# A change to a kernel

A Trainium2 kernel in raw Bass. Each change is traced through the code before it is run; then its result is given, and at the end why.

## The inputs

From the reference program:

~~~python
D_MODEL = 1024
BATCH = 1
SEQ = 1024
DEPTH = 1
HEAD_DIM = 64
A_HEADS = 8
A_KV = 2
A_REP = A_HEADS // A_KV
A_WINDOW = 128
A_BLOCK = 128
B_HEADS = 8
B_KV = 2
B_REP = B_HEADS // B_KV
CMP_LEN = 32
CMP_STRIDE = 16
CMP_HIDDEN = 256
SEL_BLOCK = 64
SEL_TOPN = 16
SEL_Q_CHUNK = 64
B_WINDOW = 512
B_WIN_BLOCK = 128
N_BUCKETS = 32
MAX_EXACT = 16
MAX_DIST = 128
TOTAL_HEADS = A_HEADS + B_HEADS
N_GROUPS = 4
EXPERTS_PER_GROUP = 8
N_EXPERTS = N_GROUPS * EXPERTS_PER_GROUP
TOP_K_IN_GROUP = 2
EXPERT_FF = 512
MOE_BLOCK = 128
RMS_EPS = 1e-5
NEG = -1e30
FORCE = 1e9
A_QW = A_HEADS * HEAD_DIM
A_KVW = A_KV * HEAD_DIM
B_QW = B_HEADS * HEAD_DIM
B_KVW = B_KV * HEAD_DIM
IN_SIZES = (A_QW, A_KVW, A_KVW, B_QW, B_KVW, B_KVW, B_KVW, B_KVW, B_KVW, B_KVW, 3 * B_HEADS, 2 * D_MODEL)
IN_COLS = sum(IN_SIZES)
kernel_name = "hybrid_swa_sink_nsa_hier_moe"
_drawn_inputs = setup_inputs
def setup_inputs(seed: int = 0) -> dict:
    key = jax.random.key(seed)
    keys = iter(jax.random.split(key, 24))
    nrm = lambda shape, scale: jax.random.normal(next(keys), shape, jnp.float32) * scale
    L = DEPTH
    return {
        "x": nrm((BATCH, SEQ, D_MODEL), 1.0),
        "rel_bias": nrm((N_BUCKETS, TOTAL_HEADS), 0.5),
        "norm_mix": 1.0 + nrm((L, D_MODEL), 0.1),
        "w_in": nrm((L, D_MODEL, IN_COLS), D_MODEL ** -0.5),
        "a_sinks": nrm((L, A_HEADS), 0.5),
        "cmp_pos_k": nrm((L, CMP_LEN, HEAD_DIM), 0.5),
        "cmp_w1_k": nrm((L, CMP_LEN * HEAD_DIM, CMP_HIDDEN), (CMP_LEN * HEAD_DIM) ** -0.5),
        "cmp_w2_k": nrm((L, CMP_HIDDEN, HEAD_DIM), CMP_HIDDEN ** -0.5),
        "cmp_pos_v": nrm((L, CMP_LEN, HEAD_DIM), 0.5),
        "cmp_w1_v": nrm((L, CMP_LEN * HEAD_DIM, CMP_HIDDEN), (CMP_LEN * HEAD_DIM) ** -0.5),
        "cmp_w2_v": nrm((L, CMP_HIDDEN, HEAD_DIM), CMP_HIDDEN ** -0.5),
        "w_br_a": nrm((L, A_QW, D_MODEL), A_QW ** -0.5),
        "w_br_b": nrm((L, B_QW, D_MODEL), B_QW ** -0.5),
        "w_out": nrm((L, D_MODEL, D_MODEL), D_MODEL ** -0.5),
        "norm_ffn": 1.0 + nrm((L, D_MODEL), 0.1),
        "w_group": nrm((L, D_MODEL, N_GROUPS), D_MODEL ** -0.5),
        "b_group": nrm((L, N_GROUPS), 0.01),
        "w_expert": nrm((L, D_MODEL, N_EXPERTS), D_MODEL ** -0.5),
        "b_expert": nrm((L, N_EXPERTS), 0.01),
        "w1": nrm((L, N_EXPERTS, D_MODEL, EXPERT_FF), D_MODEL ** -0.5),
        "w3": nrm((L, N_EXPERTS, D_MODEL, EXPERT_FF), D_MODEL ** -0.5),
        "w2": nrm((L, N_EXPERTS, EXPERT_FF, D_MODEL), EXPERT_FF ** -0.5),
        "norm_final": 1.0 + nrm((D_MODEL,), 0.1),
    }
def setup_inputs(seed=0):
    import zlib
    import numpy as np
    out = dict(_drawn_inputs(seed))
    spreads = {}
    factors = {'a_sinks': 6.97, 'b_group': 3.968, 'b_expert': 4.384}
    for name, (base, spread) in spreads.items():
        noise = np.random.default_rng([zlib.crc32(name.encode()), seed]).standard_normal(out[name].shape)
        drawn = base * np.exp(spread * noise) if base else spread * noise
        out[name] = __import__('jax').numpy.asarray(drawn.astype(out[name].dtype))
    for name, factor in factors.items():
        out[name] = (out[name] * factor).astype(out[name].dtype)
    return out
~~~

## The kernel

This version passes the check below. Parts that the changes do not touch are left out, as marked.

~~~python
from contextlib import ExitStack
import numpy as np
import concourse.bass as bass
from concourse import mybir
F32 = mybir.dt.float32
BF16 = mybir.dt.bfloat16
I32 = mybir.dt.int32
ALU = mybir.AluOpType
ACT = mybir.ActivationFunctionType
X = mybir.AxisListType.X
P = 128
SEQ = 1024
D = 1024
DH = 64
# ... lines 15 to 17 left out
NE = 32
NG = 4
EPG = NE // NG
# ... lines 21 to 28 stand in the diff
SC = DH ** -0.5
GELU_C = 0.7978845608028654
# ... lines 31 to 56 left out
def build(nc, t, out):
# ... lines 58 to 62 left out
    def scratch(name, shape, dt=F32):
        return nc.dram_tensor(name, shape, dt, kind="Internal").ap()
# ... lines 65 to 71 stand in the diff
    BA = sb("BA", [P, 25600])
    def wa(a, b, pat=None, /, **kw):
        v = WA[:, a:b]
        return v.rearrange(pat, **kw) if pat else v
    def ba(a, b, pat=None, /, **kw):
        v = BA[:, a:b]
        return v.rearrange(pat, **kw) if pat else v
# ... lines 79 to 83 left out
    no_row = wa(20480, 20992).bitcast(I32)
# ... lines 85 to 103 left out
    mT = ba(8192, 16384, "p (t k n) -> p t k n", t=TT, k=KT)
# ... lines 105 to 109 left out
    ident = sb("ident", [P, P])
    tri = sb("tri", [P, P], BF16)
    ones = sb("ones", [P, P], BF16)
    winmask = sb("winmask", [P, P], BF16)
# ... lines 114 to 135 left out
    starts_i = sb("starts_i", [P, NE + 1], I32)
    ids = sb("ids", [P, 4], I32)
    PS = ctx.enter_context(nc.psum_tensor("PS", [P, 8, 512], F32))
    names = """small_in gT_in x_in0 x_in1 x_in2 x_in3 x_in4 x_in5 x_in6 x_in7 const_ready std_done xs_ready xT_ps hnT_done
        w_in0 w_in1 w_in2 w_in3 w_in4 w_in5 vg_in w1_in0 w1_in1 proj_ps proj_act proj_dve
        kz_zero bias_ps bias_vec bias_out bias_in dve_step pool_step xblk_done hid_ps gelu_act gelu_dve cmp_ps cmp_done
# ... lines 142 to 149 stand in the diff
    w_in_k = w_in.rearrange("(k p) n -> p k n", p=P)
    blocks = [("kc", BKC, BKC + 64), ("vc", BVC, BVC + 64)]
# ... lines 152 to 185 left out
    NS = len(slots)
    def slot(s):
# ... lines 188 to 193 stand in the diff
    for n, u in enumerate(units):
        spent += unit_cost(u)
# ... lines 196 to 201 left out
                tile_done_at.setdefault(n, []).append(step_no // KT - 1)
        steps_at.append(here)
# ... lines 204 to 218 stand in the diff
    fjunk = wa(16384, 17408)
    slot_at = [(wa, 0), (wa, 12288), (ba, 12288)]
    W1 = [at(o, o + 4096, "p (k n) -> p k n", k=KT) for at, o in slot_at]
    W3 = [at(o + 4096, o + 8192, "p (k n) -> p k n", k=KT) for at, o in slot_at]
    W2 = [at(o + 8192, o + 12288, "p (k n) -> p k n", k=4) for at, o in slot_at]
    NW = len(slot_at)
# ... lines 225 to 235 left out
    next_row = small[:, 84:116]
    slot_f = small[:, 116:132].rearrange("p (t c) -> p t c", c=2)
# ... lines 238 to 241 left out
    entry = small[:, 368:496].bitcast(I32).rearrange("p (t n) -> p t n", t=TT)
    slotx_i = small[:, 496:512].bitcast(I32).rearrange("p (t c) -> p t c", c=2)
    cnt_i = ba(5312, 5344).bitcast(I32)
    nblk_i = ba(5344, 5376).bitcast(I32)
    starts_f = ba(5376, 5376 + NE + 1)
    base32 = ba(5440, 5472)
    moved = ba(5472, 5488)
    reach, far, block_row, number = ba(5504, 5536), ba(5536, 5537), ba(5537, 5538), ba(5538, 5539)
    block_row_i = BA[0:1, 5540:5540 + P].bitcast(I32)
# ... lines 251 to 265 stand in the diff
    junk2 = ba(24576, 25600)
    wdiag = ba(24576, 25600, "p (j c n) -> p j c n", j=TT // 2, c=2)
# ... lines 268 to 274 stand in the diff
            src = t[name].rearrange(order, p=P)[bass.ds(e, 1)].rearrange("e p k n -> (e p) k n")
            sp.dma_start(dst[par][:, :, :], src).then_inc(S[f"we{3 * par + j}"], 16)
    def summed(i):
        return fin_h[:, i, :] if i % 2 else PS[:, i:i + 2, :].rearrange("p a n -> p (a n)")
    def store_out(sp, i):
        sp.wait_ge(S["comb_done"], i + 1)
# ... lines 281 to 325 left out
    def _(sp):
# ... lines 327 to 367 left out
        sp.wait_ge(S["kz_zero"], 1)
        ids_z = ids_d.rearrange("r n -> (r n)").rearrange("(p a n) -> p a n", p=P, n=128)
        rows_z = rows_d.rearrange("r n -> (r n)").rearrange("(p a n) -> p a n", p=P, n=512)
        sp.dma_start(ids_z, no_row[:, 0:128].unsqueeze(1).to_broadcast([P, NE + 1, 128])) \
            .then_inc(S["zero_done"], 16)
        for n in range(NGT):
            dt, j, hf = n // 4, n // 2 % 2, n % 2
            sp.wait_ge(S["gate_act"], n + 1)
            sp.dma_start(gates_d[dt, :, j, 512 * hf:512 * hf + 512], gst[:, n % 2, :]).then_inc(S[f"gst{n % 2}"], 16)
# ... lines 377 to 383 stand in the diff
        for b in range(2):
            sp.wait_ge(S[f"gst{b}"], 16 * NGT // 2)
        for dt in range(KT):
# ... lines 387 to 390 left out
            for j in range(2):
                for g in range(2):
                    sp.dma_start(wbr[DH * g:DH * g + DH, b, 4 * j:4 * j + 4, :],
                                 wbr_d[j][g, :, :, P * dt:P * dt + P]).then_inc(S[f"m_in{b}"], 16)
            sp.dma_start(gin[:, b, :, :], gates_d[dt]).then_inc(S[f"m_in{b}"], 16)
            if dt == 2:
                sp.wait_ge(S["t_done"], len(groups))
# ... lines 398 to 407 stand in the diff
            if i >= 2:
# ... lines 409 to 419 left out
        sp.dma_start(h2_d[SEQ - P:SEQ, :], h2[:, (TT - 1) % 2, :]).then_inc(S[f"h2_st{(TT - 1) % 2}"], 16)
# ... lines 421 to 425 left out
        load_expert(sp, 2, 2, rows_first=True)
        sp.wait_ge(S["routed"], 1)
        def reload(e, par):
            used = sp.value_load(starts_i[0:1, bass.ds(e - NW + 1, 1)], min_val=1, max_val=MAXB)
# ... lines 430 to 435 left out
        sp.wait_ge(S["y_ps"], sp.value_load(starts_i[0:1, NE - 2:NE - 1], min_val=1, max_val=MAXB))
        for i in range(TT):
            sp.dma_start(fin_h[:, i, :], h2_d[P * i:P * i + P, :]).then_inc(S[f"fin_in{i}"], 16)
        sp.dma_start(gfin[:, :], t["norm_final"].partition_broadcast(P)).then_inc(S["gfin_in"], 16)
# ... lines 440 to 444 left out
    def _(pe):
# ... lines 446 to 449 left out
        def turn_tokens(i):
# ... lines 451 to 456 left out
            mm.then_inc(S["xT_ps"], 1)
# ... lines 458 to 511 left out
        def scores(u):
# ... lines 513 to 528 left out
            if br == "A":
                for g in range(2):
                    rows = slice(DH * g, DH * g + DH)
# ... lines 532 to 537 left out
            else:
                w = 1 if br == "S" else 2
                for a in range(0, n, 512):
                    e = min(n, a + 512)
                    for g in range(2):
                        rows, bank = slice(DH * g, DH * g + DH), 2 * ((u + g) % 2) + a // 512
# ... lines 544 to 562 left out
        def values(i, br):
# ... lines 564 to 574 left out
            else:
                bank, w = 7, "ASW".index(br)
# ... lines 577 to 582 left out
        def gate_step(step):
# ... lines 584 to 592 left out
            if k == KT - 1:
                mm.then_inc(S["gate_in"], 1)
# ... lines 595 to 635 left out
        def router(i):
            pe.wait_ge(S["h2T_done"], i + 1)
            if i == 0:
                pe.wait_ge(S["wr_ready"], 1)
# ... lines 640 to 646 left out
        def rank(i):
            pe.wait_ge(S["assigned"], i + 1)
# ... lines 649 to 651 left out
            pe.matmul(PS[:, 7, NE:2 * NE], ones[:, :], assign[:, NE * i:NE * i + NE], start=True, stop=True) \
                .then_inc(S["route_ps"], 1)
# ... lines 654 to 658 left out
        for i in range(TT):
# ... lines 660 to 668 left out
                router(i - 1)
# ... lines 670 to 679 stand in the diff
        pe.wait_ge(S["h2_done"], TT - 1)
# ... lines 681 to 687 left out
        keep_busy(24)
# ... lines 689 to 705 stand in the diff
        pe.wait_ge(S["x_blk"], 16)
        turn_rows()
# ... lines 708 to 747 stand in the diff
            i = 2 * j
            pe.wait_ge(S[f"fin_in{i}"], 16)
            for n in range(2):
                cols = slice(512 * n, 512 * n + 512)
                pe.matmul(PS[:, 2 * j + n, :], ident[:, :], fin_h[:, i, cols], start=True, stop=False)
# ... lines 753 to 757 left out
            mm.then_inc(S["fin_ps"], 1)
    @block.scalar
    def _(act):
        act.dma_start(gT[:, :], t["norm_mix"].rearrange("(k p) -> p k", p=P), allow_slow_non_contiguous=True) \
            .then_inc(S["gT_in"], 16)
        act.wait_ge(S["eps_ready"], 1)
        nc.scalar.activation(esk[:, 0, 0:1], eps_t[:, :], ACT.Sqrt)
        for i in range(TT):
            act.wait_ge(S[f"x_in{i}"], 16)
            nc.scalar.activation(xsq, xt[i], ACT.Square, accum_out=stat[:, 0, i:i + 1]).then_inc(S["act_step"], 1)
            act.wait_ge(S["act_step"], i + 1)
            nc.scalar.activation(stat[:, 1, i:i + 1], stat[:, 0, i:i + 1], ACT.Sqrt, bias=eps_t[:, :],
                                 scale=1.0 / D).then_inc(S["std_done"], 1)
        for j, (name, c, h) in enumerate(jobs):
# ... lines 772 to 776 left out
            if j in (15, 23):
                w = 0 if j == 15 else 1
                act.wait_ge(S["gelu_arg"], w + 1)
                nc.scalar.activation(gel[:, 1, :], gel[:, 0, :], ACT.Tanh, scale=GELU_C).then_inc(S["gelu_act"], 1)
            if j == 23:
                act.wait_ge(S["proj_act"], 12)
                act.wait_ge(S["proj_dve"], 6)
                nc.scalar.activation(gates[:, :, :], gates[:, :, :], ACT.Tanh, scale=0.5).then_inc(S["tanh_gates"], 1)
# ... lines 785 to 810 left out
        def gate_tiles(n):
            for m in tile_done_at.get(n, ()):
                act.wait_ge(S["gate_in"], m + 1)
                if m >= 2:
                    act.wait_ge(S[f"gst{m % 2}"], 16 * (m // 2))
                nc.scalar.activation(gst[:, m % 2, :], PS[:, 6, :], ACT.Tanh, scale=0.5).then_inc(S["gate_act"], 1)
# ... lines 817 to 820 left out
        def move_output(i, br):
# ... lines 822 to 824 left out
            nc.scalar.copy(dst, PS[:, 7, :].rearrange("p (r t) -> p r t", r=REP)).then_inc(S["o_evac"], 1)
# ... lines 826 to 840 left out
        for i in range(TT + 1):
            if i >= 1:
# ... lines 843 to 846 left out
                nc.scalar.copy(h2T[:, m % 2, :, :].rearrange("p (a k) n -> p a (k n)", a=2), PS[:, 4:6, :]) \
                    .then_inc(S["h2T_done"], 1)
            if i < TT:
                act.wait_ge(S["h2_done"], i + 1)
                nc.scalar.activation(junk2[:, :], h2[:, i % 2, :], ACT.Square,
                                     accum_out=stat[:, 0, i:i + 1]).then_inc(S["act_step"], 1)
                act.wait_ge(S["act_step"], TT + i + 1)
# ... lines 854 to 885 stand in the diff
                act.wait_ge(S["comb_sum"], i // 2 + 1)
            else:
                act.wait_ge(S["fin_ps"], i // 2 + 1)
            nc.scalar.activation(fjunk[:, :], summed(i), ACT.Square,
                                 accum_out=stat[:, 0, i:i + 1]).then_inc(S["act_step"], 1)
            act.wait_ge(S["act_step"], 2 * TT + i + 1)
            nc.scalar.activation(stat[:, 1, i:i + 1], stat[:, 0, i:i + 1], ACT.Sqrt, bias=eps_t[:, :],
                                 scale=1.0 / D).then_inc(S["comb_std"], 1)
    @block.vector
    def _(dve):
        steps = [0]
        def step(ins):
            steps[0] += 1
            ins.then_inc(S["dve_step"], 1)
            dve.wait_ge(S["dve_step"], steps[0])
        dve.wait_ge(S["gT_in"], 16)
        def scale_tokens(i):
            dve.wait_ge(S["std_done"], i + 1)
            step(dve.reciprocal(stat[:, 2, i:i + 1], stat[:, 1, i:i + 1]))
            if i >= 2:
                dve.wait_ge(S["xT_ps"], i - 1)
            dve.tensor_scalar(xs[:, i % 2, :], xt[i], stat[:, 2, i:i + 1], None, ALU.mult).then_inc(S["xs_ready"], 1)
        def take_tokens(m):
            dve.wait_ge(S["xT_ps"], m + 1)
# ... lines 910 to 922 left out
        def blocks_plus_pos(w):
            b = c2[:, w, 0, 0:1]
            src = bass.AP(b.tensor, b.offset, [list(b.ap[0]), [2, 16], [SEQ, 2], [16, NB]])
            dve.tensor_tensor(xblk[:, :, :, :], src, pos[:, w, :].unsqueeze(2).unsqueeze(3).to_broadcast([P, 16, 2, NB]),
                              ALU.add).then_inc(S["xblk_done"], 1)
        for j, (name, c, h) in enumerate(jobs):
# ... lines 929 to 937 left out
            if j == 5:
                dve.tensor_scalar(nsink[:, :, :], sinks[:, :, :], -1.0, None, ALU.mult).then_inc(S["nsink_done"], 1)
                dve.wait_ge(S["bias_ps"], 1)
                for w in range(2):
                    dve.tensor_tensor(tab_vec[:, w, :], PS[0:8, 4 + w, 0:RV], hmask[:, w, :], ALU.add).then_inc(S["bias_vec"], 1)
# ... lines 943 to 946 left out
            if j in (15, 23):
# ... lines 948 to 953 left out
                dve.tensor_tensor(gel[:, 0, :], gel[:, 0, :], gel[:, 2, :], ALU.mult).then_inc(S["gelu_arg"], 1)
# ... lines 955 to 957 left out
            if j == 21:
                dve.wait_ge(S["cmp_ps"], 1)
                dve.wait_ge(S["kz_zero"], 1)
# ... lines 961 to 963 left out
            if j == 27:
                dve.wait_ge(S["tanh_gates"], 1)
# ... lines 966 to 973 left out
        def front(n):
# ... lines 975 to 977 left out
            if br == "A":
# ... lines 979 to 983 left out
                dve.tensor_tensor(esk[:, v, :], ngm[:, v, :], sinks[:, :, h], ALU.add).then_inc(S["front"], 1)
# ... lines 985 to 1039 left out
        for pi in range(2 * KT):
# ... lines 1041 to 1049 left out
            dve.tensor_tensor(dst, tmp[:, m, 0, :].rearrange("p (t n) -> p t n", n=P),
                              tmp[:, m, 1, :].rearrange("p (t n) -> p t n", n=P), ALU.add).then_inc(S["merge_dve"], 1)
# ... lines 1052 to 1060 left out
        def choose(m):
# ... lines 1062 to 1070 left out
            dve.tensor_tensor(assign[:, NE * m:NE * m + NE], onehot[:, m, 0, :], onehot[:, m, 1, :], ALU.add) \
                .then_inc(S["assigned"], 1)
            step(dve.tensor_tensor(hit[:, m:m + 1], onehot[:, m, 0, 0:1], onehot[:, m, 1, 0:1], ALU.add))
        def place(m):
            dve.wait_ge(S["route_ps"], m + 1)
            step(dve.tensor_tensor(row32, next_row, PS[:, 7, 0:NE], ALU.add))
            dve.tensor_scalar(sel[:, m, :], sel_no, row32[:, 0:1], hit[:, m:m + 1], ALU.is_equal, ALU.mult) \
                .then_inc(S["sel_done"], 1)
            step(dve.tensor_tensor(next_row, next_row, PS[:, 7, NE:2 * NE], ALU.add))
# ... lines 1080 to 1086 stand in the diff
        dve.wait_ge(S["wr_ready"], 1)
        dve.wait_ge(S["tables"], 1)
        for i in range(TT + 1):
# ... lines 1090 to 1094 left out
            if i < TT:
# ... lines 1096 to 1102 left out
                dve.scalar_tensor_tensor(h2[:, i % 2, :], src, 0.5, xr[:, i % 2, :], ALU.mult, ALU.add) \
# ... lines 1104 to 1106 left out
                step(dve.reciprocal(stat[:, 2, i:i + 1], stat[:, 1, i:i + 1]))
                dve.scalar_tensor_tensor(mT[:, i, :, :], h2[:, i % 2, :].rearrange("p (n k) -> p k n", k=KT),
# ... lines 1109 to 1123 stand in the diff
            dst = starts_f[:, 1:NE + 1] if k == 4 else sums[1 - k % 2][:, 16:48]
# ... lines 1125 to 1132 stand in the diff
        step(dve.scalar_tensor_tensor(reach, starts_f[:, 0:NE], number, reach, ALU.is_le, ALU.mult))
        step(dve.tensor_reduce(far, reach, X, ALU.max))
        dve.scalar_tensor_tensor(block_row, number, float(SLOTS), far, ALU.mult, ALU.add).then_inc(S["row_col"], 1)
        dve.wait_ge(S["row_ps"], 1)
        dve.tensor_copy(block_row_i, PS[0:1, 6, 0:P]).then_inc(S["row_tab"], 1)
        step(dve.scalar_tensor_tensor(base32, starts_f[:, 0:NE], float(SLOTS), first_row, ALU.mult, ALU.subtract))
# ... lines 1139 to 1141 left out
        dve.tensor_tensor(slots_i[:, :, :].rearrange("p c t -> p t c"), moved.rearrange("p (t c) -> p t c", c=2), slot_f,
                          ALU.add).then_inc(S["slots_done"], 1)
        dve.wait_ge(S["route_exp"], 1)
        step(dve.tensor_reduce(G8[6], G4[4][:, :, :], X, ALU.add))
        step(dve.scalar_tensor_tensor(G8[7], G8[5], 1.0, G8[6], ALU.add, ALU.mult))
        step(dve.reciprocal(tokw[:, 0, :], G8[7]))
        step(dve.tensor_tensor(tokw[:, 1, :], tokw[:, 0, :], G8[5], ALU.mult))
        for j in range(TT // 2):
# ... lines 1150 to 1169 stand in the diff
                return
            dve.wait_ge(S[f"fin_in{i}"], 16)
            dve.wait_ge(S[f"g_in{i}"], 32)
            step(dve.scalar_tensor_tensor(fin_h[:, i, :], fin_y[:, i, 0, :], tokw[:, 0, i:i + 1], fin_h[:, i, :],
                                          ALU.mult, ALU.add))
            dve.scalar_tensor_tensor(fin_h[:, i, :], fin_y[:, i, 1, :], tokw[:, 1, i:i + 1], fin_h[:, i, :],
                                     ALU.mult, ALU.add).then_inc(S["comb_sum"], 1)
        for n in range(TT + 1):
# ... lines 1178 to 1182 left out
            dve.wait_ge(S["comb_std"], i + 1)
            step(dve.reciprocal(stat[:, 2, i:i + 1], stat[:, 1, i:i + 1]))
            dve.scalar_tensor_tensor(fin_h[:, i, :], summed(i), stat[:, 2, i:i + 1], gfin[:, :],
                                     ALU.mult, ALU.mult).then_inc(S["comb_done"], 1)
    @block.gpsimd
    def _(pool):
        steps = [0]
        def step(ins):
            steps[0] += 1
            ins.then_inc(S["pool_step"], 1)
            pool.wait_ge(S["pool_step"], steps[0])
        g = nc.gpsimd
        g.memset(eps_t[:, :], EPS).then_inc(S["eps_ready"], 1)
# ... lines 1196 to 1201 left out
        step(g.affine_select(out=ident[:, :], in_=ident[:, :], compare_op=ALU.not_equal, fill=1.0, base=0,
                             pattern=[[-1, P]], channel_multiplier=1))
        pool.sem_inc(S["const_ready"], 1)
        for dst, src in SMALL:
# ... lines 1206 to 1212 stand in the diff
        step(g.affine_select(out=winmask[:, :], in_=winmask[:, :], compare_op=ALU.is_gt, fill=8 * NEG, base=0,
                        pattern=[[1, P]], channel_multiplier=-1))
        step(g.affine_select(out=rowok[:, :], in_=rowok[:, :], compare_op=ALU.is_ge, fill=0.0, base=-31,
                        pattern=[[0, 1]], channel_multiplier=1))
        g.affine_select(out=cmpmask[:, :, :], in_=cmpmask[:, :, :], compare_op=ALU.is_ge, fill=8 * NEG, base=-31,
                        pattern=[[P, TT], [-16, 64]], channel_multiplier=1).then_inc(S["masks_ready"], 1)
# ... lines 1219 to 1235 left out
        pool.dma_start(gff_k, t["norm_ffn"].rearrange("(k p) -> p k", p=P),
                       allow_slow_non_contiguous=True).then_inc(S["wr_in"], 16)
        pool.dma_start(wr[:, :, 0:NG], t["w_group"].rearrange("(k p) n -> p k n", p=P)).then_inc(S["wr_in"], 16)
        pool.dma_start(wr[:, :, NG:NG + NE], t["w_expert"].rearrange("(k p) n -> p k n", p=P)).then_inc(S["wr_in"], 16)
        pool.dma_start(rbias[:, 0:NG], t["b_group"].partition_broadcast(P)).then_inc(S["wr_in"], 16)
        pool.dma_start(rbias[:, NG:NG + NE], t["b_expert"].partition_broadcast(P)).then_inc(S["wr_in"], 16)
        step(g.iota(rev4, [[-1, NG]], base=NG, channel_multiplier=0, allow_small_or_imprecise_dtypes=True))
# ... lines 1243 to 1256 stand in the diff
            .then_inc(S["wr_ready"], 1)
        def scatter_ids(i):
            pool.wait_ge(S["slotx_done"], i + 1)
            for c in range(2):
                g.indirect_dma_start(ids_d[:, :], bass.IndirectOffsetOnAxis(ap=slotx_i[:, i, c:c + 1], axis=0),
                                     entry[:, i, :], None).then_inc(S["scattered"], 16)
        pool.wait_ge(S["zero_done"], 16 * (ZPARTS + 1))
        for i in range(TT - 2):
            scatter_ids(i)
# ... lines 1266 to 1298 stand in the diff
            for c in range(2):
                g.indirect_dma_start(fin_y[:, i, c, :], None, rows_d[0:MAXB * SLOTS, :],
                                     bass.IndirectOffsetOnAxis(ap=slots_i[:, c, i:i + 1], axis=0)).then_inc(S[f"g_in{i}"], 16)
# ... lines 1302 to 1312 left out
    arrays.update(bucket_hot=hot, distance_mask=mask)
# ... lines 1314 to 1321 left out
~~~

## The check

Each version is built for the chip and then run in the instruction-level simulator with its race detector on. The run must end, and the outputs must be finite and agree with the reference within bounds. A version can fail by a data race, a semaphore race, a deadlock, NaN or inf, wrong values, a read of memory that it has not written, or a refusal by the build. The simulator fills memory that was never written with NaN and refuses most reads of bytes that still belong to an earlier tile.

## Change 1, to the kernel above

~~~diff
--- before.py
+++ after.py
@@ -21,8 +21,9 @@
 FF = 512
 TT = SEQ // P
 KT = D // P
-SLOTS = 64
-MAXB = NE + 2 * SEQ // SLOTS
+SLOTS = 32
+MAXB = 2 * NE + 2 * SEQ // SLOTS - 2
+FIRST = 2 * SLOTS
 ENTRY = 16
 EPS = 1e-5
 NEG = -1e30
@@ -65,7 +66,7 @@
     rvec_d = scratch("rvec_d", (16, P, RV))
     h2_d = scratch("h2_d", (SEQ, D))
     rows_d = scratch("rows_d", (MAXB * SLOTS, D))
-    hn_d = scratch("hn_d", (2 * SEQ, D // 2))
+    hn_d = scratch("hn_d", (SEQ, D))
     ids_d = scratch("ids_d", ((NE + 1) * SEQ, ENTRY), I32)
     gates_d = scratch("gates_d", (KT, P, 2, SEQ))
     WA = sb("WA", [P, 24576])
@@ -142,8 +143,8 @@
         s_ready front exp_done back scaled t_done evac_act evac_dve pv_done o_evac
         m_in0 m_in1 merge_ps gate_act merge_dve wout_in gff_in xr_in0 xr_in1 out_ps h2_done h2_std
         hn2_done h2T_ps h2T_done log_ps log_done zero_done routed scattered hn_st ids_in rows_due row_col row_ps row_tab ids_held slotx_done slots_done wr_in
-        we0 we1 we2 we3 we4 we5 we6 we7 we8 x_blk x_tr xT_evac mm1 mm3 tanh_done hid_done hT_ps hT_done y_ps y_evac y_st
-        g_in0 g_in1 fin_in0 fin_in1 fin_in2 fin_in3 fin_in4 fin_in5 fin_in6 fin_in7 g_in2 g_in3 g_in4 g_in5 g_in6 g_in7 comb_std comb_done out_st0 out_st1 act_step h2_st0 h2_st1 gate_in gw_in0 gw_in1 gst0 gst1 hu_done loop_left gelu_arg tanh_gates nsink_done comb_sum gfin_in assigned wdiag_done fin_ps eps_ready wr_ready sel_done first_ps first_ids marks_done second_ps second_ids route_arg route_exp route_ps masks_ready tables y_free""".split()
+        we0 we1 we2 we3 we4 we5 we6 we7 we8 x_blk x_tr xT_evac mm13 tanh_done hid_done hT_ps hT_done y_ps y_evac y_st
+        g_in0 g_in1 fin_in0 fin_in1 fin_in2 fin_in3 fin_in4 fin_in5 fin_in6 fin_in7 g_in2 g_in3 g_in4 g_in5 g_in6 g_in7 comb_std comb_done out_st0 out_st1 act_step h2_st0 h2_st1 gate_in gw_in0 gw_in1 gst0 gst1 hu_done loop_left gelu_arg tanh_gates nsink_done comb_sum gfin_in assigned wdiag_done fin_ps eps_ready wr_ready sel_done first_ps first_ids rows_asked route_arg route_exp route_ps masks_ready tables y_free""".split()
     S = {n: sem(n) for n in names}
     block = ctx.enter_context(nc.Block())
     w_in = t["w_in"]
@@ -188,6 +189,7 @@
         return slots[s] if 0 <= s < NS else []
     NGT = 4 * KT
     ZPARTS = 8
+    ZROWS = MAXB * SLOTS * D // (512 * P)
     steps_at, tile_done_at = [], {}
     whole = sum(unit_cost(u) for u in units[:-4])
     spent, step_no = 0.0, 0
@@ -204,15 +206,15 @@
     assert step_no == NGT * KT
     def groups_before(n, parity):
         return (n + 1 - parity) // 2
-    xin = ba(8192, 8704)
-    xT = ba(9216, 9728, "p (k n) -> p k n", k=KT)
-    xT_out = xT.rearrange("p (h c) n -> p c h n", h=2)
-    xT_ps = PS[:, 7, :].rearrange("p (c h n) -> p c h n", c=4, h=2)
-    th = ba(9728, 9984)
-    hu = ba(9984, 10240)
-    hv = ba(10240, 10496)
-    hT = ba(10496, 10752, "p (j n) -> p j n", j=2)
-    ysb = ba(10752, 11264)
+    xin = BA[0:SLOTS, 8192:9216]
+    xT = ba(9216, 9472, "p (k n) -> p k n", k=KT)
+    xT_ps = PS[:, 7, 0:KT * SLOTS].rearrange("p (k n) -> p k n", k=KT)
+    th = BA[0:FIRST, 9728:9984]
+    hu = BA[FIRST:2 * FIRST, 9984:10240]
+    hv = BA[0:FIRST, 10240:10496]
+    hT = ba(10496, 10624, "p (j n) -> p j n", j=2)
+    hT_ps = PS[:, 2, 0:2 * FIRST].rearrange("p (j n) -> p j n", j=2)
+    ysb = BA[0:SLOTS, 10752:11776]
     fin_h = ba(12288, 20480, "p (t n) -> p t n", t=TT)
     fin_y = wa(0, 16384, "p (t k n) -> p t k n", t=TT, k=2)
     gfin = ba(20480, 21504)
@@ -251,15 +253,12 @@
     spread = ba(640, 1152, "p (j n) -> p j n", n=NE)
     assign = sb("assign", [P, 2 * P], BF16)
     gates_flat = gates[:, :, :].rearrange("p t n -> p (t n)")
-    sel_no = gates_flat[:, 0:SLOTS]
+    sel_no = gates_flat[:, 0:FIRST]
     hit = gates_flat[:, 64:72]
     gff_k = gates_flat[:, 72:80]
-    tok_f = gates_flat[:, 80:112].rearrange("p (h m c) -> p h m c", h=2, c=2)
-    tok = winmask[:, 0:32].rearrange("p (h m c) -> p h m c", h=2, c=2)
+    tok_f = gates_flat[:, 80:96].rearrange("p (m c) -> p m c", c=2)
+    tok = winmask[:, 0:16].rearrange("p (m c) -> p m c", c=2)
     sel = cmpmask[:, :, :]
-    mark = BA[:, 5760:6272].bitcast(BF16).rearrange("p (m c n) -> p m c n", m=TT, c=2)
-    place1 = ba(5700, 5716, "p (m c) -> p m c", c=2)
-    row1 = ba(5720, 5721)
     sums = [gates_flat[:, 96:144], gates_flat[:, 144:192]]
     wr = ba(23552, 24320, "p (k n) -> p k n", k=KT)
     rbias = ba(24320, 24356)
@@ -268,7 +267,7 @@
     def load_expert(sp, e, par, used=None, rows_first=False):
         for j, (name, dst, k) in enumerate((("w1", W1, KT), ("w3", W3, KT), ("w2", W2, 4))):
             if used is not None:
-                sp.wait_ge(S[("mm1", "mm3", "y_ps")[j]], used)
+                sp.wait_ge(S[("mm13", "mm13", "y_ps")[j]], used)
             if rows_first and j == 1:
                 sp.wait_ge(S["x_blk"], 16)
             order = "e (k p) n -> e p k n" if name == "w2" else "e (p k) n -> e p k n"
@@ -377,7 +376,7 @@
             if hf == 1 and n // 2 + 2 < 2 * KT:
                 gate_weights(n // 2 + 2)
             if n < ZPARTS:
-                a, e = MAXB * n // ZPARTS, MAXB * (n + 1) // ZPARTS
+                a, e = ZROWS * n // ZPARTS, ZROWS * (n + 1) // ZPARTS
                 sp.dma_start(rows_z[:, a:e, :], no_row.bitcast(F32).unsqueeze(1).to_broadcast([P, e - a, 512])) \
                     .then_inc(S["zero_done"], 16)
         wbr_d = [t[n].rearrange("(g r d) n -> g d r n", g=2, r=REP) for n in ("w_br_a", "w_br_b")]
@@ -398,10 +397,9 @@
                 sp.wait_ge(S["pv_done"], len(pv_order))
                 sp.dma_start(wout[:, :, :], t["w_out"].rearrange("(k p) n -> p k n", p=P)).then_inc(S["wout_in"], 16)
                 sp.dma_start(gff, t["norm_ffn"].partition_broadcast(P)).then_inc(S["gff_in"], 16)
-        hn_rows = hn_d.rearrange("(t h) n -> t (h n)", h=2)
         def store_normed(i):
             sp.wait_ge(S["hn2_done"], i + 1)
-            sp.dma_start(hn_rows[P * i:P * i + P, :], mT[:, i, :, :].rearrange("p k n -> p (k n)")) \
+            sp.dma_start(hn_d[P * i:P * i + P, :], mT[:, i, :, :].rearrange("p k n -> p (k n)")) \
                 .then_inc(S["hn_st"], 16)
         sp.wait_ge(S["merge_ps"], 2 * KT)
         for i in range(TT):
@@ -670,10 +668,8 @@
             project(i, 1, range(KT // 2, KT)).then_inc(S["out_ps"], 1)
         def first_rows(m):
             pe.wait_ge(S["sel_done"], m + 1)
-            for h in range(2):
-                mm = pe.matmul(PS[DH * h:DH * h + DH, 0, 0:2], sel[:, m, :], tok[:, h, m, :],
-                               start=(m == 0), stop=(m == TT - 1), skip_group_check=True)
-            return mm
+            return pe.matmul(PS[0:FIRST, 0, 0:2], sel[:, m, :], tok[:, m, :],
+                             start=(m == 0), stop=(m == TT - 1), skip_group_check=True)
         def keep_busy(count):
             for _ in range(count):
                 pe.transpose(PS[:, 1, 0:P], ident[:, :], ident[:, :])
@@ -689,17 +685,10 @@
         rank(TT - 1)
         first_rows(TT - 1).then_inc(S["first_ps"], 1)
         pe.wait_ge(S["h2_done"], TT)
-        pe.wait_ge(S["marks_done"], 1)
-        for m in range(TT):
-            for c in range(2):
-                for h in range(2):
-                    mm = pe.matmul(PS[DH * h:DH * h + DH, 2, 0:2], mark[:, m, c, :], tok[:, h, m, :],
-                                   start=(m == 0 and c == 0), stop=(m == TT - 1 and c == 1), skip_group_check=True)
-        mm.then_inc(S["second_ps"], 1)
         keep_busy(10)
         def turn_rows():
-            for c in range(4):
-                mm = pe.transpose(PS[:, 7, P * c:P * c + P], xin[:, P * c:P * c + P], ident[:, :])
+            for k in range(KT):
+                mm = pe.transpose(xT_ps[:, k, :], xin[:, P * k:P * k + P], ident[0:SLOTS, 0:SLOTS])
             mm.then_inc(S["x_tr"], 1)
         pe.sem_inc(S["x_tr"], 1)
         pe.wait_ge(S["slotx_done"], TT)
@@ -708,40 +697,54 @@
         pe.wait_ge(S["row_col"], 1)
         pe.transpose(PS[0:1, 6, 0:P], block_row, ident[:, :]).then_inc(S["row_ps"], 1)
         pe.wait_ge(S["routed"], 1)
-        def expert(e, nth, par):
-            lo = pe.value_load(starts_i[0:1, bass.ds(e, 1)], min_val=0, max_val=MAXB)
-            hi = pe.value_load(starts_i[0:1, bass.ds(e + 1, 1)], min_val=1, max_val=MAXB)
-            landed = pe.snap(nth * 16)
-            with pe.Fori(lo, hi) as b:
-                rows_in = pe.snap(b * 16 + 32)
-                pe.wait_ge(S["xT_evac"], b + 1)
-                for bank, w in ((0, W1), (1, W3)):
-                    pe.wait_ge(S[f"we{3 * par + bank}"], landed)
-                    for k in range(KT):
-                        for h in range(2):
-                            mm = pe.matmul(PS[DH * h:DH * h + DH, bank, 0:256], xT[:, k, :],
-                                           w[par][:, k, 256 * h:256 * h + 256], start=(k == 0), stop=(k == KT - 1))
-                    mm.then_inc(S["mm1" if bank == 0 else "mm3"], 1)
-                halves = [pe.snap(b * 2 + 1), pe.snap(b * 2 + 2)]
-                pe.wait_ge(S["x_blk"], rows_in)
-                turn_rows()
-                for j in range(2):
-                    pe.wait_ge(S["hid_done"], halves[j])
-                    pe.transpose(PS[:, 2 + 2 * j, 0:P], hv[:, P * j:P * j + P], ident[:, :]).then_inc(S["hT_ps"], 1)
-                pe.wait_ge(S[f"we{3 * par + 2}"], landed)
-                for j in range(2):
-                    pe.wait_ge(S["hT_done"], halves[j])
-                    for h in range(2):
-                        for n in range(2):
-                            mm = pe.matmul(PS[DH * n:DH * n + DH, 3, :], hT[:, j, SLOTS * h:SLOTS * h + SLOTS],
-                                           W2[par][:, 2 * h + j, 512 * n:512 * n + 512],
-                                           start=(j == 0 and h == 0), stop=(j == 1 and h == 1))
-                mm.then_inc(S["y_ps"], 1)
-        with pe.Fori(0, NE // NW) as e3:
+        def hidden_sums(b, par, landed):
+            pe.wait_ge(S["xT_evac"], pe.snap(b + 1))
+            for n in range(2):
+                pe.wait_ge(S[f"we{3 * par + n}"], landed)
+            for k in range(KT):
+                for q in range(4):
+                    w = (W1, W3)[q // 2][par]
+                    mm = pe.matmul(PS[SLOTS * q:SLOTS * q + SLOTS, 0, 0:256], xT[:, k, :],
+                                   w[:, k, 256 * (q % 2):256 * (q % 2) + 256], start=(k == 0), stop=(k == KT - 1))
+            mm.then_inc(S["mm13"], 1)
+            pe.wait_ge(S["x_blk"], pe.snap(b * 16 + 32))
+            turn_rows()
+        def put_out(n_done, par, landed):
+            pe.wait_ge(S["hT_done"], n_done)
+            pe.wait_ge(S["y_evac"], n_done)
+            pe.wait_ge(S[f"we{3 * par + 2}"], landed)
+            for j in range(2):
+                for h in range(2):
+                    for n in range(4):
+                        mm = pe.matmul(PS[SLOTS * n:SLOTS * n + SLOTS, 3, 0:256], hT[:, j, SLOTS * h:SLOTS * h + SLOTS],
+                                       W2[par][:, 2 * h + j, 256 * n:256 * n + 256],
+                                       start=(j == 0 and h == 0), stop=(j == 1 and h == 1))
+            mm.then_inc(S["y_ps"], 1)
+        def turn_hidden(b):
+            pe.wait_ge(S["hid_done"], pe.snap(b + 1))
+            for j in range(2):
+                mm = pe.transpose(hT_ps[:, j, :], hv[:, P * j:P * j + P], ident[0:FIRST, 0:FIRST])
+            mm.then_inc(S["hT_ps"], 1)
+        def expert(e, par, landed, landed_before):
+            lo = pe.value_load(starts_i[0:1, bass.ds(e, 1)], min_val=0, max_val=MAXB - 2)
+            hi = pe.value_load(starts_i[0:1, bass.ds(e + 1, 1)], min_val=2, max_val=MAXB)
+            hidden_sums(lo, par, landed)
+            if landed_before is not None:
+                put_out(lo, (par - 1) % NW, landed_before)
+            turn_hidden(lo)
+            with pe.Fori(lo + 1, hi) as b:
+                hidden_sums(b, par, landed)
+                put_out(b, par, landed)
+                turn_hidden(b)
+        for e in range(NW):
+            expert(e, e, 16, None if e == 0 else 16)
+        with pe.Fori(1, NE // NW) as e3:
             for par in range(NW):
-                expert(e3 * NW + par, e3 + 1, par)
+                expert(e3 * NW + par, par, pe.snap(e3 * 16 + 16), pe.snap(e3 * 16 if par == 0 else e3 * 16 + 16))
         for e in range(NE - NE % NW, NE):
-            expert(e, e // NW + 1, e % NW)
+            expert(e, e % NW, 16 * (e // NW + 1), 16 * ((e - 1) // NW + 1))
+        total = pe.value_load(starts_i[0:1, NE:NE + 1], min_val=2 * NE, max_val=MAXB)
+        put_out(total, (NE - 1) % NW, 16 * ((NE - 1) // NW + 1))
         pe.wait_ge(S["loop_left"], 1)
         pe.wait_ge(S["wdiag_done"], TT)
         for j in range(TT // 2):
@@ -854,32 +857,35 @@
                 nc.scalar.activation(stat[:, 1, i:i + 1], stat[:, 0, i:i + 1], ACT.Sqrt, bias=eps_t[:, :],
                                      scale=1.0 / D).then_inc(S["h2_std"], 1)
         act.wait_ge(S["x_tr"], 2)
-        nc.scalar.copy(xT_out, xT_ps).then_inc(S["xT_evac"], 1)
+        nc.scalar.copy(xT, xT_ps).then_inc(S["xT_evac"], 1)
         act.wait_ge(S["route_arg"], 1)
         nc.scalar.activation(G4[4][:, :, :], G4[3][:, :, :], ACT.Exp)
         nc.scalar.activation(G8[5][:, :], G8[4][:, :], ACT.Exp).then_inc(S["route_exp"], 1)
         act.wait_ge(S["routed"], 1)
-        total = act.value_load(starts_i[0:1, NE:NE + 1], min_val=NE, max_val=MAXB)
+        total = act.value_load(starts_i[0:1, NE:NE + 1], min_val=2 * NE, max_val=MAXB)
+        act.sem_inc(S["y_evac"], 1)
         def gate_and_rows(b):
-            act.wait_ge(S["mm1"], b + 1)
-            nc.scalar.activation(th[:, :], PS[:, 0, 0:256], ACT.Tanh, scale=0.5).then_inc(S["tanh_done"], 1)
+            act.wait_ge(S["mm13"], b + 1)
+            nc.scalar.activation(th, PS[0:FIRST, 0, 0:256], ACT.Tanh, scale=0.5).then_inc(S["tanh_done"], 1)
             act.wait_ge(S["x_tr"], b + 3)
-            act.wait_ge(S["mm3"], b + 1)
-            nc.scalar.copy(xT_out, xT_ps).then_inc(S["xT_evac"], 1)
+            nc.scalar.copy(xT, xT_ps).then_inc(S["xT_evac"], 1)
         def put_rows(b):
             act.wait_ge(S["y_ps"], b + 1)
-            nc.scalar.copy(ysb[:, :], PS[:, 3, :]).then_inc(S["y_evac"], 1)
-            act.wait_ge(S["y_evac"], b + 1)
-            for n in range(2):
-                act.dma_start(rows_d[bass.ds(b * SLOTS, SLOTS), 512 * n:512 * n + 512],
-                              ysb[DH * n:DH * n + DH, :]).then_inc(S["y_st"], 16)
+            for n in range(4):
+                y = nc.scalar.copy(ysb[:, 256 * n:256 * n + 256], PS[SLOTS * n:SLOTS * n + SLOTS, 3, 0:256])
+            y.then_inc(S["y_evac"], 1)
+            act.wait_ge(S["y_evac"], b + 2)
+            act.dma_start(rows_d[bass.ds(b * SLOTS, SLOTS), :], ysb).then_inc(S["y_st"], 16)
         gate_and_rows(0)
+        gate_and_rows(1)
         put_rows(0)
-        with act.Fori(1, total) as b:
+        with act.Fori(2, total) as b:
             gate_and_rows(b)
-            act.wait_ge(S["y_st"], act.snap(b * 32))
-            put_rows(b)
-        act.wait_ge(S["y_st"], act.snap(total * 32))
+            act.wait_ge(S["y_st"], act.snap(b * 16 - 16))
+            put_rows(act.snap(b - 1))
+        act.wait_ge(S["y_st"], act.snap(total * 16 - 16))
+        put_rows(act.snap(total - 1))
+        act.wait_ge(S["y_st"], act.snap(total * 16))
         act.sem_inc(S["loop_left"], 1)
         for i in range(TT):
             if i % 2:
@@ -1080,7 +1086,10 @@
             step(dve.tensor_tensor(pick, onehot[:, m, :, :], row32.unsqueeze(1).to_broadcast([P, 2, NE]), ALU.mult))
             if m == TT - 1:
                 dve.wait_ge(S["first_ps"], 1)
-                dve.tensor_scalar(ids[:, 2:3], PS[:, 0, 0:1], PS[:, 0, 1:2], None, ALU.add).then_inc(S["first_ids"], 1)
+                for n in range(2):
+                    rows = slice(SLOTS * n, SLOTS * n + SLOTS)
+                    dve.tensor_scalar(ids[0:SLOTS, 2 + n:3 + n], PS[rows, 0, 0:1], PS[rows, 0, 1:2], None, ALU.add) \
+                        .then_inc(S["first_ids"], 1)
             step(dve.tensor_reduce(slot_f[:, m, :], pick, X, ALU.add))
             dve.tensor_copy(slotx_i[:, m, :], slot_f[:, m, :]).then_inc(S["slotx_done"], 1)
         dve.wait_ge(S["gff_in"], 16)
@@ -1109,15 +1118,10 @@
                                          stat[:, 2, i:i + 1], gff.rearrange("p (n k) -> p k n", k=KT),
                                          ALU.mult, ALU.mult).then_inc(S["hn2_done"], 1)
         place(TT - 1)
-        step(dve.tensor_scalar(row1, next_row[:, 0:1], float(SLOTS), float(SEQ - SLOTS), ALU.is_le, ALU.mult))
-        step(dve.tensor_scalar(place1, slot_f, row1[:, 0:1], float(SLOTS), ALU.subtract, ALU.subtract))
-        dve.tensor_tensor(mark.rearrange("p m c n -> p (m c) n"),
-                          place1.rearrange("p m c -> p (m c)").unsqueeze(2).to_broadcast([P, 2 * TT, SLOTS]),
-                          sel_no.unsqueeze(1).to_broadcast([P, 2 * TT, SLOTS]), ALU.is_equal).then_inc(S["marks_done"], 1)
         dve.wait_ge(S["tables"], 2)
         step(dve.scalar_tensor_tensor(cnt_i, next_row, float(SLOTS - 1), first_row, ALU.add, ALU.subtract))
-        step(dve.tensor_scalar(nblk_i, cnt_i, 6, None, ALU.arith_shift_right))
-        step(dve.tensor_scalar(sums[0][:, 16:48], nblk_i, 1, None, ALU.max))
+        step(dve.tensor_scalar(nblk_i, cnt_i, 5, None, ALU.arith_shift_right))
+        step(dve.tensor_scalar(sums[0][:, 16:48], nblk_i, 2, None, ALU.max))
         step(dve.memset(starts_f[:, 0:1], 0.0))
         for k in range(5):
             src, far_by = sums[k % 2], 2 ** k
@@ -1125,8 +1129,6 @@
             step(dve.tensor_tensor(dst, src[:, 16:48], src[:, 16 - far_by:48 - far_by], ALU.add))
         step(dve.tensor_copy(starts_i[:, :], starts_f[:, :]))
         dve.sem_inc(S["routed"], 1)
-        dve.wait_ge(S["second_ps"], 1)
-        dve.tensor_scalar(ids[:, 3:4], PS[:, 2, 0:1], PS[:, 2, 1:2], None, ALU.add).then_inc(S["second_ids"], 1)
         step(dve.tensor_tensor(G4[3][:, :, :], lgs[:, :, 0:NG], top[:, 0, :].unsqueeze(2).to_broadcast([P, TT, NG]), ALU.subtract))
         dve.tensor_tensor(G8[4], top[:, 2, :], top[:, 1, :], ALU.subtract).then_inc(S["route_arg"], 1)
         step(dve.scalar_tensor_tensor(reach, starts_f[:, 0:NE], -float(SLOTS), first_row, ALU.mult, ALU.add))
@@ -1150,20 +1152,16 @@
             for c in range(2):
                 dve.tensor_scalar(wdiag[:, j, c, :], ident[:, :], tokw[:, c, 2 * j:2 * j + 1], None, ALU.mult) \
                     .then_inc(S["wdiag_done"], 1)
-        total = dve.value_load(starts_i[0:1, NE:NE + 1], min_val=NE, max_val=MAXB)
+        total = dve.value_load(starts_i[0:1, NE:NE + 1], min_val=2 * NE, max_val=MAXB)
         with dve.Fori(0, total) as b:
+            dve.wait_ge(S["mm13"], b + 1)
             dve.wait_ge(S["tanh_done"], b + 1)
-            dve.scalar_tensor_tensor(hu[:, :], th[:, :], 1.0, PS[:, 0, 0:256], ALU.add, ALU.mult).then_inc(S["hu_done"], 1)
+            dve.scalar_tensor_tensor(hu, th, 1.0, PS[0:FIRST, 0, 0:256], ALU.add, ALU.mult).then_inc(S["hu_done"], 1)
             dve.wait_ge(S["hu_done"], b + 1)
-            dve.wait_ge(S["mm3"], b + 1)
-            halves = [dve.snap(b * 2 + 1), dve.snap(b * 2 + 2)]
-            for j in range(2):
-                part = slice(P * j, P * j + P)
-                dve.scalar_tensor_tensor(hv[:, part], hu[:, part], 0.5, PS[:, 1, part], ALU.mult, ALU.mult) \
-                    .then_inc(S["hid_done"], 1)
-            for j in range(2):
-                dve.wait_ge(S["hT_ps"], halves[j])
-                dve.tensor_copy(hT[:, j, :], PS[:, 2 + 2 * j, 0:P]).then_inc(S["hT_done"], 1)
+            dve.scalar_tensor_tensor(hv, hu, 0.5, PS[FIRST:2 * FIRST, 0, 0:256], ALU.mult, ALU.mult) \
+                .then_inc(S["hid_done"], 1)
+            dve.wait_ge(S["hT_ps"], b + 1)
+            dve.tensor_copy(hT, hT_ps).then_inc(S["hT_done"], 1)
         dve.wait_ge(S["gfin_in"], 16)
         def add_rows(i):
             if i % 2 == 0:
@@ -1206,7 +1204,7 @@
             pool.dma_start(dst, src, allow_slow_non_contiguous=True).then_inc(S["small_in"], 16)
         step(g.memset(kcz[:, :], 0.0))
         step(g.memset(vcz[:, :], 0.0))
-        g.memset(no_row, 2 * SEQ).then_inc(S["kz_zero"], 1)
+        g.memset(no_row, SEQ).then_inc(S["kz_zero"], 1)
         pool.wait_ge(S["kz_zero"], 1)
         step(g.affine_select(out=tri[:, :], in_=tri[:, :], compare_op=ALU.is_gt, fill=0.0, base=0,
                         pattern=[[1, P]], channel_multiplier=-1))
@@ -1243,14 +1241,13 @@
         step(g.iota(rev32, [[-1, NE]], base=NE, channel_multiplier=0, allow_small_or_imprecise_dtypes=True))
         step(g.iota(first_row, [[SEQ, NE]], base=0, channel_multiplier=0, allow_small_or_imprecise_dtypes=True))
         step(g.iota(next_row, [[SEQ, NE]], base=0, channel_multiplier=0, allow_small_or_imprecise_dtypes=True))
-        step(g.iota(sel_no, [[1, SLOTS]], base=0, channel_multiplier=0, allow_small_or_imprecise_dtypes=True))
-        step(g.iota(tok_f[:, :, :, 0], [[1, 2], [0, TT]], base=0, channel_multiplier=2, allow_small_or_imprecise_dtypes=True))
-        step(g.iota(tok_f[:, :, :, 1], [[0, 2], [2 * P, TT]], base=0, channel_multiplier=0,
-                    allow_small_or_imprecise_dtypes=True))
+        step(g.iota(sel_no, [[1, FIRST]], base=0, channel_multiplier=0, allow_small_or_imprecise_dtypes=True))
+        step(g.iota(tok_f[:, :, 0], [[0, TT]], base=0, channel_multiplier=1, allow_small_or_imprecise_dtypes=True))
+        step(g.iota(tok_f[:, :, 1], [[P, TT]], base=0, channel_multiplier=0, allow_small_or_imprecise_dtypes=True))
         step(g.tensor_copy(tok, tok_f))
         for buf in sums:
             step(g.memset(buf[:, 0:16], 0.0))
-        g.iota(entry, [[2 * P, TT], [1, ENTRY]], base=0, channel_multiplier=2).then_inc(S["tables"], 1)
+        g.iota(entry, [[P, TT], [0, ENTRY]], base=0, channel_multiplier=1).then_inc(S["tables"], 1)
         pool.wait_ge(S["tables"], 1)
         pool.wait_ge(S["wr_in"], 80)
         g.tensor_tensor(wr[:, :, 0:NG + NE], wr[:, :, 0:NG + NE], gff_k.unsqueeze(2).to_broadcast([P, KT, NG + NE]), ALU.mult) \
@@ -1266,33 +1263,34 @@
         pool.wait_ge(S["out_ps"], TT)
         g.iota(number, [[0, 1]], base=0, channel_multiplier=1, allow_small_or_imprecise_dtypes=True).then_inc(S["tables"], 1)
         scatter_ids(TT - 2)
-        pool.wait_ge(S["first_ids"], 1)
+        pool.wait_ge(S["first_ids"], 2)
         pool.wait_ge(S["hn_st"], 16 * TT)
-        g.indirect_dma_start(xin[:, :], None, hn_d[:, :], bass.IndirectOffsetOnAxis(ap=ids[:, 2:3], axis=0)) \
+        g.indirect_dma_start(xin, None, hn_d[:, :], bass.IndirectOffsetOnAxis(ap=ids[0:SLOTS, 2:3], axis=0)) \
             .then_inc(S["x_blk"], 16)
         scatter_ids(TT - 1)
-        pool.wait_ge(S["second_ids"], 1)
         pool.wait_ge(S["x_tr"], 2)
-        g.indirect_dma_start(xin[:, :], None, hn_d[:, :], bass.IndirectOffsetOnAxis(ap=ids[:, 3:4], axis=0)) \
+        g.indirect_dma_start(xin, None, hn_d[:, :], bass.IndirectOffsetOnAxis(ap=ids[0:SLOTS, 3:4], axis=0)) \
             .then_inc(S["x_blk"], 16)
         pool.wait_ge(S["scattered"], 16 * 2 * TT)
         def load_ids(row):
-            for n in range(2):
-                pool.dma_start(ids[SLOTS * n:SLOTS * n + SLOTS, 0:1], ids_d[bass.ds(row, SLOTS), n:n + 1],
-                               allow_slow_non_contiguous=True).then_inc(S["ids_in"], 16)
+            pool.dma_start(ids[0:SLOTS, 0:1], ids_d[bass.ds(row, SLOTS), 0:1],
+                           allow_slow_non_contiguous=True).then_inc(S["ids_in"], 16)
         pool.wait_ge(S["row_tab"], 1)
         load_ids(pool.value_load(block_row_i[0:1, 2:3], min_val=0, max_val=NE * SEQ))
-        total = pool.value_load(starts_i[0:1, NE:NE + 1], min_val=NE, max_val=MAXB)
+        total = pool.value_load(starts_i[0:1, NE:NE + 1], min_val=2 * NE, max_val=MAXB)
+        pool.wait_ge(S["ids_in"], 16)
+        g.tensor_copy(ids[0:SLOTS, 1:2], ids[0:SLOTS, 0:1]).then_inc(S["ids_held"], 1)
         with pool.Fori(2, total + 1) as b:
-            pool.wait_ge(S["ids_in"], pool.snap(b * 32 - 32))
+            pool.wait_ge(S["ids_held"], pool.snap(b - 1))
+            load_ids(pool.value_load(block_row_i[0:1, bass.ds(b + 1, 1)], min_val=0, max_val=NE * SEQ))
             pool.wait_ge(S["x_tr"], pool.snap(b + 1))
             pool.sem_inc(S["rows_due"], 1)
-            g.tensor_copy(ids[:, 1:2], ids[:, 0:1]).then_inc(S["ids_held"], 1)
-            pool.wait_ge(S["ids_held"], pool.snap(b - 1))
+            g.indirect_dma_start(xin, None, hn_d[:, :], bass.IndirectOffsetOnAxis(ap=ids[0:SLOTS, 1:2], axis=0),
+                                 bounds_check=SEQ - 1, oob_is_err=False, engine_sem=S["rows_asked"]).then_inc(S["x_blk"], 16)
+            pool.wait_ge(S["ids_in"], pool.snap(b * 16))
+            pool.wait_ge(S["rows_asked"], pool.snap(b - 1))
             pool.sem_inc(S["rows_due"], 1)
-            g.indirect_dma_start(xin[:, :], None, hn_d[:, :], bass.IndirectOffsetOnAxis(ap=ids[:, 1:2], axis=0),
-                                 bounds_check=2 * SEQ - 1, oob_is_err=False).then_inc(S["x_blk"], 16)
-            load_ids(pool.value_load(block_row_i[0:1, bass.ds(b + 1, 1)], min_val=0, max_val=NE * SEQ))
+            g.tensor_copy(ids[0:SLOTS, 1:2], ids[0:SLOTS, 0:1]).then_inc(S["ids_held"], 1)
         pool.wait_ge(S["slots_done"], 1)
         pool.wait_ge(S["loop_left"], 1)
         for i in range(TT):
~~~

### Trace

1. Hunks in order.
 - Constants: `SLOTS` 64→32, `MAXB` = 64+64-2 = 126, `FIRST` = 64.
 - DRAM: `hn_d` becomes (1024, 1024). Names: `mm13` replaces `mm1`/`mm3`; `rows_asked` replaces `marks_done`, `second_ps` and `second_ids`. `ZROWS` added.
 - Views: `xin`, `xT`, `th`, `hu`, `hv`, `hT`, `hT_ps` (bank 2), `ysb`, `sel_no`, `tok_f`, `tok`; `mark`, `place1`, `row1` removed.
 - SP: reload waits, zero fill, `store_normed`.
 - PE: `first_rows`, second-row matmuls removed, `turn_rows`, expert loop pipelined over banks 0, 2, 3, 7.
 - ACT: `gate_and_rows`, `put_rows`, `y_evac` starts at 1.
 - DVE: two `first_ids`, shift 5, max 2, block loop.
 - Pool: `no_row` value, iotas, gathers, id prefetch.

2. Does 126 bound the blocks? Each expert takes max(2, ceil(c/32)), counts sum to 2048, and none exceeds 1024. The excess over 2 is at most (c-33)/32 rounded up to whole blocks; two experts of 1024 give 30+30, total 124. The table `block_row_i` has 128 entries, and the last index, `b + 1` at b=total, is at most 127. Indices fit.

3. Zero fill: 126·32·1024/(512·128) = 63 = `ZROWS`, split 0,7,15,…,63, matching `rows_z`. `no_row` holds 1024, one past `bounds_check=SEQ - 1`, so empty rows are skipped and keep finite old data.

4. Is `xin` always initialised? The first gather uses `ids[0:SLOTS, 2:3]`, where an unmatched row sums to 0, a legal token; all 32 rows of 1024 columns are written. Later skips leave those rows defined.

5. Token ids: `tok_f` holds p and 128m; both are exact in bf16 (up to 127, and multiples of 128 up to 896). `sel[:, m, :]` is 64 wide, so `PS[0:FIRST, 0, 0:2]` holds expert 0's rows 0..63. Rows 32..63 are block 1, and `max 2` guarantees expert 0 owns it. Both DVE reads increment `first_ids`, and Pool waits for 2. Removing the second matmuls drops `marks_done`; bank 7 reuse is still behind `pe.wait_ge(S["slotx_done"], TT)`.

6. Overlap with `mT` (8192..16384): every new view ends by 11776, below `fin_h` at 12288. The gather waits `hn_st` 16·TT and `first_ids`, which follows `first_ps`, issued on PE after the last router work. Matmuls complete in program order, so the old bytes are free.

7. Layout: `mT` flat index 128k+n is feature 8n+k. `turn_rows` sends chunk k to `xT_ps[:, k, :]`, shape [128, 32], from K=32 inputs and `ident[0:32, 0:32]`. Eight chunks fill 256 columns, which `xT` 9216..9472 holds. The feature map used with W1/W3 is unchanged.

8. Bank 0: q=0,1 carry W1 halves on partitions 0..63, q=2,3 W3 on 64..127. Does one `start` clear another group? The Trainium skill's page PSUM — Partial Sum Buffer gives the cleared zone as bank × written quadrants; each q owns one 32-partition quadrant. Bank 3's four n groups are likewise separate.

9. DVE operands: `hu` output at 64, inputs `th` and PSUM at 0. Then `hv` reads SBUF at 64 and PSUM at 64. Each instruction has one SBUF tensor and one PSUM tensor, so the two-SBUF-input quadrant rule is not reached. `hT[:, j, 32h:32h+32]` is ff 256h+128j+p, exactly `W2[:, 2h+j]`.

10. First trips. PE block 0: `xT_evac` 1, `mm13` 1, `x_blk` 32, `x_tr` 3, then `hid_done` 1, `hT_ps` 1. Block 1: `xT_evac` 2 (ACT after tanh 0), `mm13` 2, `x_blk` 48, `put_out(1)` with `hT_done` 1 and `y_evac` 1 from the `sem_inc`, `y_ps` 1. ACT does gates 0 and 1 before `put_rows(0)`; gate 1 needs `x_tr` 4, issued before `put_out(1)`. Is there a cycle at block 2? ACT gate 2 needs `mm13` 3, given before `put_out(2)`, which needs `y_evac` 2 from `put_rows(0)`. Progress holds.

11. Middle trip b=10. Bank 0 overwrite: `hid_done` 10 was waited in `turn_hidden(9)`, and `xT_evac` 11 covers tanh 9. Bank 2 overwrite: `put_out(10)` waited `hT_done` 10. DVE rewriting `hT` waits `hT_ps` 11, posted after the matmuls reading the old one. `ysb` reuse: `y_st` 144 = nine stores before `put_rows(9)`. Closed by these counts.

12. `put_rows` increments only on its fourth copy. Could the DMA read earlier quarters early? ScalarE is strict FIFO per the Trainium skill's TensorE: Matmul & The Clock Gate page, although that speaks of queues; the printed `G4[4]`/`route_exp` pair shows the same one-increment form. This is slightly open, not a shown fault.

13. Last trips. `put_out(total)` needs `y_evac` total, reached by `put_rows(total-2)`. `put_rows(total-1)` waits 16·(total-1), then 16·total, then `loop_left`. `hidden_sums(total-1)` waits `x_blk` 16(total+1): two early gathers plus total-1 loop gathers. Equal.

14. Weights: loop e3=1, par 0 is expert 3: landed 32, previous slot 2 landed 16. Expert 30: 176, previous 160. Last `put_out`: slot 1, 176. Reloads wait `mm13` or `y_ps` through expert e-3. SP's `fin_h` load waits through expert 29, the last user of slot 2.

15. Pool: b=2 waits `ids_held` 1, loads block 3 ids in column 0, waits `x_tr` 3, gathers by column 1, waits `ids_in` 32 and `rows_asked` 1, then rewrites column 1. Is column 1 still being read? The offsets are consumed when GpSimd's Q7 cores make the descriptors; `engine_sem=S["rows_asked"]` appears to mark that point. The Trainium skill does not say what this argument orders. If it fired early or the detector tied offsets to DMA completion, this would race. Its name and count fit the intended meaning. Only one `ids_in` and one `x_blk` transfer are in flight at a time.

16. Builder limits: PE now unrolls eight `expert` bodies instead of five, each with several snaps. The register capacity is not shown, so no failure follows.

17. Arithmetic elsewhere: shift 5 with `SLOTS - 1` is ceil; `base32` scales by `SLOTS`; gathered rows stay below 4032. The final PE stage waits `loop_left`, covering banks 0, 3 and 7; bank 2 is covered by `hT_done` total.

18. Weighing: no count or layout fault was found. The riskiest access is the early rewrite of `ids[0:SLOTS, 1:2]`, closed by `pool.wait_ge(S["rows_asked"], pool.snap(b - 1))`; register pressure comes second. The forecast is that the version should pass.

Verdict before the run: it passes the check (chance of passing: 77 in 100).

### Result

The version failed with a data race.

~~~text
RaceCondition: Single-core race (core 0)
WRITE(ids) without proper synchronization with prior op READ(ids) that updates x_blk to 48, but this WRITE only waited on x_blk >= 32.
Prior Instruction I-9599 :  PL DMACopy out=[dt.float32@BA_set+8192:[[25600, 32], [1, 1024]]] in=[dt.float32@hn_d_set:[[1024, 1024], [1, 1024]], dt.int32@ids_set+1:[[4, 32], [1, 1]], R[Pool_val_1023_9597]] queue=qPoolDynamic mode=Copy oob_is_err=False cce_op=AluOpType.bypass single_packet=False ant_dge_precooked=False  update:S[x_blk]+=16 update:S[rows_asked]++1
Current Instruction I-9605 :  PL TensorCopy out=[dt.int32@ids_set+1:[[4, 32], [1, 1]]] in=[dt.int32@ids_set:[[4, 32], [1, 1]]]  update:S[ids_held]++1
~~~

## Why change 1 failed

Another version passed the same check. Against the failing version (the hunks that bear on the fault; 4 others are left out):

~~~diff
--- before.py
+++ after.py
@@ -1286,9 +1289,9 @@
             pool.wait_ge(S["x_tr"], pool.snap(b + 1))
             pool.sem_inc(S["rows_due"], 1)
             g.indirect_dma_start(xin, None, hn_d[:, :], bass.IndirectOffsetOnAxis(ap=ids[0:SLOTS, 1:2], axis=0),
-                                 bounds_check=SEQ - 1, oob_is_err=False, engine_sem=S["rows_asked"]).then_inc(S["x_blk"], 16)
+                                 bounds_check=SEQ - 1, oob_is_err=False).then_inc(S["x_blk"], 16)
             pool.wait_ge(S["ids_in"], pool.snap(b * 16))
-            pool.wait_ge(S["rows_asked"], pool.snap(b - 1))
+            pool.wait_ge(S["x_blk"], pool.snap(b * 16 + 16))
             pool.sem_inc(S["rows_due"], 1)
             g.tensor_copy(ids[0:SLOTS, 1:2], ids[0:SLOTS, 0:1]).then_inc(S["ids_held"], 1)
         pool.wait_ge(S["slots_done"], 1)
~~~

The deciding rule comes from the message: the checker holds the indirect DMA's read of its offsets open until that DMA's `x_blk` increment, although the same instruction also shows `update:S[rows_asked]++1`.

At `b` = 2 the gather reads `ids[0:SLOTS, 1:2]` and raises `x_blk` to 48. The copy that rewrites this column waits only on `ids_in` 32 and `rows_asked` 1. Its best known `x_blk` is indirect. The earlier wait `x_tr` 3 follows PE's wait `b * 16 + 32` with `b` = 0, which gives 32. Those are the message's 48 and 32.

The passing kernel also rewrote column 1 in the loop, but only after `x_tr >= b + 1`. That value implies `x_blk` 16·b, exactly the previous gather's total. The change moved the copy behind the current gather and removed that cover.

The repair waits `x_blk` for `b * 16 + 16`, which is 48 at `b` = 2, and drops `engine_sem`. This is a real completion wait for the DMA that reads the offsets, so it orders the pair.

Harm on a chip is unclear (not run). SWDGE descriptors are written by GpSimd's Q7 cores, but the printed code does not state when the offsets are last read or when `engine_sem` fires.

The trace in hindsight. Step 15 found the exact pair and asked the right question. It then assumed from "Its name and count fit the intended meaning" that `rows_asked` ends the read of the offsets. Step 18 called this risk closed by `pool.wait_ge(S["rows_asked"], pool.snap(b - 1))`, although step 15 had written "The Trainium skill does not say what this argument orders."

The diff printed the contrast. Before, the copy stood after `x_tr` `b + 1`, hence after the previous gather's `x_blk` 16·b. After, it follows gather `b`, whose total is 16·b + 16, with no wait reaching that value. Computing 48 against the inherited 32 would have exposed the missing completion wait.

Step 2's bound is loose and does not give the figure used with it: (c-33)/32 rounded up is 31 for c = 1024. The exact excess is ceil(c/32) - 2 = 30, so its 30+30 and its final 124 stand.

To carry over. When a change moves the rewrite of an indirect DMA's offsets behind that same DMA, check that the writer waits for that DMA's own completion total. This checker did not accept an `engine_sem` count in its place.
